# A change to a kernel

A Trainium2 kernel in raw Bass. Each change is traced through the code before it is run; then its result is given, and at the end why.

## The inputs

From the reference program:

~~~python
D_MODEL = 1024
BATCH = 1
SEQ = 512
DEPTH = 2
GRID_W = 64
CTX_LEN = 256
N_MOD = 9
D_FF = 2816
RMS_EPS = 1e-6
A_HEADS = 8
A_KV_HEADS = 2
A_HEAD_DIM = 64
WINDOW = 128
BLOCK = WINDOW
ROPE_BASE = 10000.0
B_HEADS = 4
B_DK = 64
B_DV = 128
B_GATE_RANK = 16
B_GATE_NORM = 16.0
B_CHUNK = 64
POOL_WINDOWS = (2, 4, 8, 16)
POOL_GROUP = D_MODEL // len(POOL_WINDOWS)
A_Q = A_HEADS * A_HEAD_DIM
A_KV = A_KV_HEADS * A_HEAD_DIM
B_QK = B_HEADS * B_DK
B_V = B_HEADS * B_DV
PROJ_SIZES = (A_Q, A_KV, A_KV, B_QK, B_QK, B_V, B_V, 2 * B_GATE_RANK)
PROJ_DIM = A_Q + 2 * A_KV + 2 * B_QK + 2 * B_V + 2 * B_GATE_RANK
MIX_OUT = A_Q + B_V
DEPTH_2 = 1
M_HEADS = 4
M_V_DIM = 128
M_QK_DIM = 64
M_CHUNK = 64
WINDOWS = (128, 512, 2048)
DILATIONS = (1, 4, 16)
ROT_DIM = A_HEAD_DIM // 4
ROPE_THETA = 500000.0
MIX_WIDTH = M_HEADS * M_V_DIM + A_HEADS * A_HEAD_DIM
IN_COLS = sum(IN_SPLITS)
HALF_STEP = 0.5
EPS = 1e-6
NEG_INF = -1e30
_drawn_inputs = setup_inputs
def setup_inputs(seed=0):
    out = dict(first_inputs(seed))
    for name, value in second_inputs(seed + 1).items():
        if name != "x":
            out[name + "_2"] = value
    return out
def setup_inputs(seed=0):
    import zlib
    import numpy as np
    out = dict(_drawn_inputs(seed))
    spreads = {}
    factors = {'b_mod': 3.782,
     'w_a2_f': 4.567,
     'b_a_f': 8.0,
     'w_a2_b': 3.524,
     'b_a_b': 8.0,
     'sink': 8.0,
     'gla_g': 7.691,
     'b_ada_2': 2.859,
     'g_ffn1_2': 8.0,
     'g_mix_2': 8.0,
     'g_q_2': 8.0,
     'g_k_2': 8.0,
     'g_mh_2': 64.0,
     'g_ffn2_2': 23.354,
     'g_final_2': 8.437}
    for name, (base, spread) in spreads.items():
        noise = np.random.default_rng([zlib.crc32(name.encode()), seed]).standard_normal(out[name].shape)
        drawn = base * np.exp(spread * noise) if base else spread * noise
        out[name] = jnp.asarray(drawn.astype(out[name].dtype))
    for name, factor in factors.items():
        out[name] = (out[name] * factor).astype(out[name].dtype)
    return out
~~~

## The kernel

This version passes the check below. Parts that the changes do not touch are left out, as marked.

~~~python
from collections import namedtuple
from contextlib import ExitStack
import numpy as np
import concourse.bass as bass
from concourse import mybir
F32 = mybir.dt.float32
F32R = mybir.dt.float32r
BF16 = mybir.dt.bfloat16
I32 = mybir.dt.int32
ALU = mybir.AluOpType
ACT = mybir.ActivationFunctionType
AXX = mybir.AxisListType.X
D = 1024
T = 512
TC = 256
W = T + TC
FF = 2816
NF = FF // 128
NRAW = 6
# ... lines 20 to 32 left out
AQ, AK, AV, GQ, GK, GV, GR, GZ = 0, 4, 5, 6, 8, 10, 14, 18
MQ, MK, MV, MO, MG, DQ, DK, DV = 0, 2, 4, 8, 12, 13, 17, 21
NIN2 = 25
Tok = namedtuple("Tok", "sem value")
NONE = Tok(None, 0)
class Sig:
    def __init__(self, sem):
        self.sem, self.n = sem, 0
    def next(self, by=1):
        self.n += by
        return Tok(self.sem, self.n)
class Eng:
    def __init__(self, e):
        self.e, self.passed = e, {}
    def wait_ge(self, sem, value):
        if value > self.passed.get(id(sem), 0):
            self.e.wait_ge(sem, value)
            self.passed[id(sem)] = value
class Step:
    def tensor(self, pe):
        pass
    def scalar(self, act):
        pass
    def vector(self, dve):
        pass
    def gpsimd(self, pool):
        pass
    def sync(self, sp):
        pass
# ... lines 62 to 65 left out
        self.src, self.slot = src, n % NRAW
        self.view = P.RAW[:, self.slot, :]
        self.landed = P.raw[self.slot].next(16)
        self.before, P.inslot[self.slot] = P.inslot[self.slot], self
        self.users = []
class LoadStep(Step):
    def __init__(self, ld):
        self.ld = ld
    def sync(self, sp):
        ld = self.ld
        if ld.before is not None:
# ... lines 77 to 91 stand in the diff
        ring.n += 1
        at = n % ring.size
        self.ld = ld
        self.hi, self.lo = ring.WH[:, at, :], ring.WL[:, at, :]
        self.before, ring.at[at] = ring.at.get(at), self
        self.hi_done, self.lo_done = P.s["w_hi"].next(), P.s["w_lo"].next()
        ld.users = [self.hi_done, self.lo_done]
        self.used = NONE
class Ring:
    def __init__(self, WH, WL, size):
        self.WH, self.WL, self.size, self.n, self.at = WH, WL, size, 0, {}
class Split(Step):
    def __init__(self, P, src, ring):
        self.load = LoadStep(Load(P, src))
        self.u = Unit(P, self.load.ld, ring)
    def sync(self, sp):
        self.load.sync(sp)
    def scalar(self, act):
        u = self.u
        act.wait_ge(*u.ld.landed)
        if u.before is not None:
            act.wait_ge(*u.before.used)
        act.e.activation(u.hi, u.ld.view, ACT.Copy).then_inc(u.hi_done.sem, 1)
    def vector(self, dve):
        u = self.u
        dve.wait_ge(*u.hi_done)
        dve.e.tensor_tensor(u.lo, u.ld.view, u.hi.bitcast(F32), ALU.subtract).then_inc(u.lo_done.sem, 1)
def dense(pe, out, u, ws, x, wide, first, last, done=NONE):
# ... lines 120 to 129 left out
class Consts(Step):
    def __init__(self, P):
        self.P = P
        for _ in range(3):
            self.landed = P.s["const"].next(16)
        P.consts = self.landed
        self.silu = [P.s["cond"].next() for _ in range(3)]
        P.cond = self.silu[-1]
    def sync(self, sp):
        P = self.P
        sp.e.dma_start(P.VT[:, :], P.a["vecs"]).then_inc(self.landed.sem, 16)
        sp.e.dma_start(P.K[:, :], P.a["consts"]).then_inc(self.landed.sem, 16)
        sp.e.dma_start(P.SEL6[:, :, :], P.a["sel6"]).then_inc(self.landed.sem, 16)
    def tensor(self, pe):
        pe.wait_ge(*self.landed)
    def vector(self, dve):
        dve.wait_ge(*self.landed)
    def gpsimd(self, pool):
        pool.wait_ge(*self.landed)
    def scalar(self, act):
# ... lines 150 to 164 stand in the diff
        self.done = P.s["sp_diag"].next()
    def vector(self, dve):
        P = self.P
        dve.wait_ge(*P.cond)
        dve.e.tensor_tensor(self.dst.rearrange("p (k n) -> p k n", n=128),
                            P.ID.rearrange("p (o n) -> p o n", o=1).broadcast_to([128, 8, 128]),
                            P.SC[:, :, self.cond:self.cond + 1].broadcast_to([128, 8, 128]), ALU.mult).then_inc(self.done.sem, 1)
class Spread(Step):
    def __init__(self, P, diag, half, bank, after=()):
        self.P, self.diag, self.bank, self.after = P, diag, bank, after
        self.dst = diag.dst[:, half * 512:(half + 1) * 512]
        self.summed, self.done = P.s["sp_mm"].next(), P.s["sp_out"].next()
    def tensor(self, pe):
        P = self.P
        for t in self.after:
            pe.wait_ge(*t)
        pe.wait_ge(*self.diag.done)
        pe.e.matmul(P.banks[self.bank], P.ONE, self.dst, start=True, stop=True).then_inc(self.summed.sem, 1)
    def scalar(self, act):
        act.wait_ge(*self.summed)
        act.e.activation(self.dst, self.P.banks[self.bank], ACT.Copy).then_inc(self.done.sem, 1)
class ModRow:
    def __init__(self, P, blk, row):
        self.P, self.blk, self.row = P, blk, row
        self.conds = [P.CC, P.CX] if blk == 0 and row < 5 else [P.CC]
        self.src = [P.a["w_modt"][blk, row * 8 + f] for f in range(8)]
        self.ld, self.dots = {}, []
class ModLoad(LoadStep):
    def __init__(self, r, f):
# ... lines 194 to 257 stand in the diff
                t = dve.e.scalar_tensor_tensor(R[:, 0, :], M, 1.0, g, ALU.add, ALU.mult)
            elif jj == 2 and blk == 1 and third == 1:
                t = dve.e.tensor_tensor(R[:, 2, :], M, P.vec("pool_scale", 0, 8), ALU.mult)
            elif jj == 2:
# ... lines 262 to 267 stand in the diff
        self.sq, self.add, self.free, self.ready = {}, {}, {}, {}
    def plan(self, k, ready):
        P = self.P
        self.free[k] = P.safree if k == 0 else P.sqfree[k % 2]
        self.ready[k] = ready
        self.sq[k] = P.s["sum_sq"].next()
        if k:
# ... lines 275 to 282 stand in the diff
        act.wait_ge(*self.free[k])
# ... lines 284 to 291 stand in the diff
            dve.wait_ge(*self.sq[j])
# ... lines 293 to 305 stand in the diff
        self.v, self.root = P.s["rs_dve"].next(), P.s["rs_act"].next()
        self.inv, self.half, self.prod, self.done = (P.s["rs_dve"].next() for _ in range(4))
    def scalar(self, act, R, V):
        act.wait_ge(*self.v)
        act.e.activation(R, V, ACT.Sqrt).then_inc(self.root.sem, 1)
    def vector(self, dve, R, V, ss, width):
        dve.wait_ge(*self.ready)
        dve.e.tensor_scalar(V, ss, 1.0 / width, EPS, ALU.mult, ALU.add).then_inc(self.v.sem, 1)
        dve.wait_ge(*self.root)
        dve.e.reciprocal(R, R).then_inc(self.inv.sem, 1)
        dve.wait_ge(*self.inv)
        dve.e.scalar_tensor_tensor(V, V, -0.5, R, ALU.mult, ALU.mult).then_inc(self.half.sem, 1)
        dve.wait_ge(*self.half)
# ... lines 319 to 351 stand in the diff
        self.hi, self.lo = {}, {}
    def x(self, k, c0):
        return (self.HH[:, k, :], self.HL[:, k, :]) if c0 == 0 else self.HC[:, k, :]
# ... lines 355 to 357 left out
class NormSplit(Step):
    def __init__(self, P, mi, segs, h, after):
        self.P, self.mi, self.segs, self.h, self.after = P, mi, segs, h, after
        self.rstd = P.rstd
        self.order = [(n, k) for n in range(len(segs)) for k in range(8)]
        self.free, self.scaled = {}, {}
        for at in self.order:
# ... lines 365 to 369 left out
        P.downfree = self.scaled[self.order[-1]]
# ... lines 371 to 375 left out
    def scalar(self, act):
        for t in self.after:
            act.wait_ge(*t)
        for n, k in self.order:
            c0, c1, j, t_, hh, hl = self.parts(n, k)
            act.wait_ge(*self.scaled[n, k])
            act.e.activation(hh, t_, ACT.Identity, bias=self.P.mod_b(self.mi, k, j)).then_inc(self.h.hi[k, c0].sem, 1)
    def vector(self, dve):
        P, h = self.P, self.h
# ... lines 385 to 391 left out
        dve.wait_ge(*self.rstd)
        dve.wait_ge(*P.modt[self.mi, 0])
        dve.wait_ge(*P.modt[self.mi, 1])
# ... lines 395 to 402 left out
class FinalNorm(Step):
    def __init__(self, P, gname, sums):
        self.P, self.gname, self.sums, self.rstd = P, gname, sums, P.rstd
        self.done = []
# ... lines 407 to 412 left out
        P.downfree = self.done[-1]
    def scalar(self, act):
        if self.sums:
            for k in range(8):
                self.sums.square(act, k)
    def vector(self, dve):
        P = self.P
        dve.wait_ge(*self.rstd)
# ... lines 421 to 426 left out
    def sync(self, sp):
        if not self.sums:
            for k in range(8):
                sp.wait_ge(*self.done[k])
                sp.e.dma_start(self.P.a["out"][:, k, :], self.P.XT[:, k, 0:T]).then_inc(self.P.stored.sem, 16)
            sp.wait_ge(*self.P.stored)
class Ffn:
    def __init__(self, P, ctx, mi, segs, h):
        self.P, self.mi, self.segs, self.h = P, mi, segs, h
# ... lines 436 to 438 left out
        sb = lambda n, s, dt: P.sb(ctx, P.name(n), s, dt)
        self.GH, self.GL = sb("GH", [128, self.NG, T], F32R), sb("GL", [128, self.NG, T], F32R)
        self.GC = sb("GC", [128, self.NG, 2 * TC], F32R) if two else None
        self.S = sb("S", [128, 2, self.w], F32)
# ... lines 443 to 451 left out
class Up(Step):
    def __init__(self, F, c, units):
        P = self.P = F.P
        self.F, self.c, self.units = F, c, units
        ns = len(F.segs)
        self.bank, self.free, self.done = {}, {}, {}
# ... lines 458 to 463 left out
        for at in order:
# ... lines 465 to 467 left out
        self.copy, self.add, self.silu, self.mul, self.hi, self.lo, self.sfree, self.sxfree = ({} for _ in range(8))
# ... lines 469 to 491 left out
        F, P = self.F, self.P
# ... lines 493 to 513 left out
        F, c = self.F, self.c
# ... lines 515 to 519 left out
    def scalar(self, act):
        F, P, c = self.F, self.P, self.c
        for q in range(2):
            for n in range(len(F.segs)):
# ... lines 524 to 536 left out
                else:
                    act.wait_ge(*self.mul[n])
                    act.wait_ge(*F.gfree.get(c - F.NG, NONE))
                    act.e.activation(gh, s, ACT.Copy).then_inc(self.hi[n].sem, 1)
    def vector(self, dve):
        F, P = self.F, self.P
        for q in range(2):
            for n in range(len(F.segs)):
# ... lines 545 to 551 left out
                if q:
# ... lines 553 to 556 left out
                    dve.e.tensor_tensor(s, s, F.SX[:, :] if n else out, ALU.mult).then_inc(self.mul[n].sem, 1)
# ... lines 558 to 560 left out
    def __init__(self, F, fs, units, sums=None):
        P = self.P = F.P
        self.F, self.fs, self.units, self.sums = F, fs, units, sums
        self.bank, self.free, self.done, self.evac = {}, {}, {}, {}
        self.ready = {(f, c0): F.gready[f, c0] for f in fs for c0, c1, j in F.segs}
# ... lines 566 to 579 left out
        P.downfree = F.dfree[b]
    def tensor(self, pe):
        F, P, fs = self.F, self.P, self.fs
# ... lines 583 to 593 left out
    def scalar(self, act):
        if self.sums:
            for d in range(8):
                self.sums.square(act, d)
    def vector(self, dve):
        F, P = self.F, self.P
# ... lines 600 to 613 left out
        self.P, self.h, self.banks, self.side = P, h, banks, side
        self.free = {b: NONE for b in banks}
# ... lines 616 to 629 left out
        self.free = pr.free[self.b]
        self.out = pr.P.banks[self.b]
        self.done = None
# ... lines 633 to 650 left out
class Evac(Step):
    def __init__(self, pr, p, dst, f, after=(), scale=1.0, bias=None, rows=None, XS=None):
        P = pr.P
        self.P, self.p, self.dst, self.f, self.after, self.scale, self.bias, self.rows = P, p, dst, f, after, scale, bias, rows
        self.ctx = p.c0 > 0
# ... lines 656 to 662 left out
        self.done = P.s["p_out"].next(self.n)
# ... lines 664 to 667 left out
    def scalar(self, act):
        p = self.p
        act.wait_ge(*p.done)
        src = p.out
        if self.ctx:
# ... lines 673 to 675 left out
            src = self.xs
# ... lines 677 to 692 left out
        P = self.P = pr.P
        self.x, self.ready, self.PR, self.RT, self.TMP, self.tables = x, ready, PR, RT, TMP, tables
        self.b, self.free = pr.sidebank()
        self.turned = P.s["side_mm"].next()
        self.sin, self.cos = P.s["rope"].next(), P.s["rope"].next()
        self.before = P.ropedone
        P.ropedone = self.done = P.s["rope"].next()
        pr.sidefree[self.b] = self.sin
    def tensor(self, pe):
        pe.wait_ge(*self.ready)
        pe.wait_ge(*self.free)
        pe.wait_ge(*self.tables)
        pe.e.matmul(self.P.banks[self.b], self.PR, self.x, start=True, stop=True).then_inc(self.turned.sem, 1)
# ... lines 706 to 716 left out
        P = self.P = pr.P
        self.src, self.n, self.dst, self.ready = src, n, dst, ready
        self.b, self.free = pr.sidebank()
        self.turned = P.vbfree[slot] = P.s["side_mm"].next()
        self.done = pr.sidefree[self.b] = P.s["turn"].next()
        P.turned = self.done
# ... lines 723 to 728 left out
    def vector(self, dve):
        dve.wait_ge(*self.turned)
        dve.e.tensor_copy(self.dst, self.P.banks[self.b][:, 0:self.n * 128].rearrange("p (n f) -> p n f", f=128)).then_inc(self.done.sem, 1)
class Halves(Step):
    def __init__(self, pr, VB, VV, pair, ready):
        P = self.P = pr.P
        self.VB, self.VV, self.pair, self.ready = VB, VV, pair, ready
        self.bank, self.turned, self.done = [], [], []
# ... lines 737 to 742 left out
        P.vbfree[0] = P.vbfree[1] = self.turned[2]
        P.turned = self.done[2]
# ... lines 745 to 762 left out
    def __init__(self, P, name, pairs, after=()):
        self.pairs, self.after = pairs, after
        for _ in pairs:
            self.landed = P.s[name].next(16)
    def gpsimd(self, pool):
        for t in self.after:
            pool.wait_ge(*t)
        for tile, src in self.pairs:
            pool.e.dma_start(tile, src).then_inc(self.landed.sem, 16)
class CopyTable(Step):
    def __init__(self, P, dst, src, landed):
        self.dst, self.src, self.landed = dst, src, landed
        self.done = P.s["table"].next()
    def scalar(self, act):
        act.wait_ge(*self.landed)
        act.e.activation(self.dst, self.src, ACT.Copy).then_inc(self.done.sem, 1)
class MixSplit(Step):
    def __init__(self, P, MIX, MH, ML, ready):
        self.MIX, self.MH, self.ML, self.ready = MIX, MH, ML, ready
        self.hi = [P.s["m_hi"].next() for _ in range(8)]
        self.lo = [P.s["m_lo"].next() for _ in range(8)]
# ... lines 784 to 795 left out
        self.P, self.mi, self.ms, self.d, self.u, self.sums = P, mi, ms, d, unit, sums
        self.b = d % 3
        self.free = bfree.get(self.b, NONE)
        self.done = unit.used = P.s["group"].next()
        self.evac = bfree[self.b] = P.s["out_add"].next()
        sums.plan(d, self.evac)
        P.downfree = NONE
# ... lines 803 to 812 left out
    def scalar(self, act):
        self.sums.square(act, self.d)
    def vector(self, dve):
        P = self.P
# ... lines 817 to 821 left out
class PoolH(Step):
    def __init__(self, P, mi, H, TT, PAD, after):
        self.P, self.mi, self.H, self.TT, self.PAD, self.after = P, mi, H, TT, PAD, after
        self.rstd = P.rstd
        self.zero = [P.s["pool_z"].next() for _ in range(2)]
        self.mul = [P.s["n_mul"].next() for _ in range(8)]
        self.h = [P.s["n_hi"].next() for _ in range(8)]
        P.downfree = self.mul[-1]
    def scalar(self, act):
        for t in self.after:
            act.wait_ge(*t)
        for k in range(8):
            act.wait_ge(*self.mul[k])
            act.e.activation(self.H[:, k, self.PAD:self.PAD + T], self.TT[:, k % 2, :], ACT.Identity,
                             bias=self.P.mod_b(self.mi, k)).then_inc(self.h[k].sem, 1)
    def vector(self, dve):
        P = self.P
# ... lines 839 to 852 left out
        self.P, self.ph, self.g, self.tiles, self.landed = P, ph, g, tiles, landed
# ... lines 854 to 857 left out
        self.free = [bfree.get(b, NONE) for b in self.bank]
        self.done = [P.s["group"].next() for _ in range(2)]
        plfree[g] = self.done[1]
    def tensor(self, pe):
        P, PL, WP = self.P, self.tiles["PL"], self.tiles["WP"]
# ... lines 863 to 879 left out
        S, i = P2, 1
# ... lines 881 to 901 left out
        self.P, self.mi, self.grp, self.o, self.sums = P, mi, grp, o, sums
# ... lines 903 to 905 left out
    def scalar(self, act):
        self.sums.square(act, self.k)
    def vector(self, dve):
        P = self.P
# ... lines 910 to 916 left out
        self.P, self.QA, self.KA, self.VA, self.MIX = P, QA, KA, VA, MIX
        self.IDB, self.ML = CB[:, 0:128], CB[:, 128:384]
        sb = lambda n, s: P.sb(ctx, P.name(n), s, F32)
        self.PP, self.PT, self.ON = sb("P", [128, 2, 640]), sb("PT", [128, 3, 640]), sb("ON", [128, 2, 512])
        self.MX, self.NM, self.DEN, self.ES = (sb(n, [128, 2, 8]) for n in ("MX", "NM", "DEN", "ES"))
        self.SK, self.NSK, self.SD = sb("SK", [128, 8]), sb("NSK", [128, 8]), sb("SD", [8, 8])
# ... lines 923 to 935 left out
    def tensor(self, pe):
        pe.wait_ge(*self.diag)
        P = self.w.P
        pe.e.matmul(P.banks[6][:, 0:8], P.ONE[0:8, :], self.w.SD[:, :], start=True, stop=True).then_inc(self.spread.sem, 1)
# ... lines 940 to 1178 left out
    def __init__(self, g, d, p):
        self.g, self.d, self.p, self.ready = g, d, p, g.gate[d, p]
        self.done = g.P.s["gla_dve"].next()
        g.scan[d, p] = self
# ... lines 1183 to 1205 left out
    def __init__(self, g, d):
        self.g, self.d, self.q = g, d, g.exps[d]
        self.done = self.q.tq = g.P.s["gla_dve"].next()
    def vector(self, dve):
        g = self.g
        dve.wait_ge(*self.q.exp)
        dve.e.scalar_tensor_tensor(g.QT[:, self.d, :, :], g.GQt[:, :, :], 0.125, g.E, ALU.mult, ALU.mult).then_inc(self.done.sem, 1)
class GlaK(Step):
    def __init__(self, g, d):
        self.g, self.d, self.q = g, d, g.exps[d]
        self.exp = self.q.kexp = g.P.s["gla_act"].next()
    def scalar(self, act):
        g = self.g
        act.wait_ge(*self.q.tq)
        act.e.activation(g.E, g.GN[self.d][:, :, 0:T], ACT.Exp, scale=0.0625).then_inc(self.exp.sem, 1)
class GlaKMul(Step):
    def __init__(self, g, d):
        self.g, self.d, self.q = g, d, g.exps[d]
        self.done = self.q.tk = g.P.s["gla_dve"].next()
    def vector(self, dve):
        g = self.g
        dve.wait_ge(*self.q.kexp)
        dve.e.tensor_tensor(g.KT[:, self.d, :, :], g.GKt[:, :, 0:T], g.E, ALU.mult).then_inc(self.done.sem, 1)
# ... lines 1229 to 1244 left out
    def __init__(self, g, d):
        self.g, self.ready = g, g.ended
        self.done = g.endexp = g.P.s["gla_act"].next()
    def scalar(self, act):
        act.wait_ge(*self.ready)
        act.e.activation(self.g.KE[:, :, :], self.g.KE[:, :, :], ACT.Exp, scale=0.0625).then_inc(self.done.sem, 1)
class GlaKE(Step):
    def __init__(self, g, d):
        self.g, self.ready = g, g.endexp
        self.done = g.kedone = g.P.s["gla_dve"].next()
    def vector(self, dve):
        g = self.g
        dve.wait_ge(*self.ready)
        dve.e.tensor_tensor(g.KE[:, :, :], g.KE[:, :, :], g.GKt[:, :, :], ALU.mult).then_inc(self.done.sem, 1)
# ... lines 1259 to 1357 left out
    def __init__(self, g, c):
        self.g, self.c = g, c
        self.done = g.P.s["gla_mm"].next()
        g.outs[c] = self
# ... lines 1362 to 1488 left out
    def __init__(self, SQ, RS, TM, RT, PR, landed, gained):
        self.SQ, self.RS, self.TM, self.RT, self.PR, self.landed, self.gained = SQ, RS, TM, RT, PR, landed, gained
        self.sqfree = self.rsfree = self.tmpfree = NONE
class QGain(Step):
    def __init__(self, P, GQ8, after):
        self.P, self.GQ8, self.after = P, GQ8, after
        self.done = P.s["rope"].next()
    def vector(self, dve):
        for t in self.after:
            dve.wait_ge(*t)
        dve.e.tensor_scalar(self.GQ8, self.P.vec("g_q_2"), 0.125, None, ALU.mult).then_inc(self.done.sem, 1)
# ... lines 1500 to 1530 left out
    def __init__(self, m):
        self.m = m
        self.t = [m.P.s["ml_act"].next() for _ in range(6)]
        m.gates = self.t[4:6]
# ... lines 1535 to 1583 left out
    def scalar(self, act):
        m, ab = self.m, self.m.EM[:, self.d, :]
        act.wait_ge(*self.sc.t[4])
        act.e.activation(ab, ab, ACT.Exp, scale=-1.0).then_inc(self.em.sem, 1)
# ... lines 1588 to 1665 left out
class MlSum(Step):
# ... lines 1667 to 1672 left out
    def tensor(self, pe):
# ... lines 1674 to 1683 left out
        pe.e.matmul(m.P.banks[3][0:36, full], m.OH[:, 35 - c:71 - c], a, start=n == 0, stop=True,
                    skip_group_check=n > 0).then_inc(self.done.sem, 1)
# ... lines 1686 to 1712 left out
    def scalar(self, act):
        m, d = self.m, self.d
        act.wait_ge(*self.last)
        act.e.activation(m.U[:, d, :], m.P.banks[3][32 * d:32 * d + 4, :], ACT.Abs).then_inc(self.abs.sem, 1)
# ... lines 1717 to 1723 left out
class MlQuot(Step):
# ... lines 1725 to 1732 left out
    def tensor(self, pe):
        m, h = self.m, self.h
        for d in range(2):
            pe.wait_ge(*m.comb[d])
            pe.wait_ge(*self.free[d])
            pe.e.matmul(m.P.banks[1 + d], m.SEL[:, h, :], m.U[:, d, :], start=True, stop=True).then_inc(self.spread[d].sem, 1)
    def vector(self, dve):
        m, h = self.m, self.h
        for d in range(2):
            x = m.NUM[:, d * 4 + h, :]
            dve.wait_ge(*self.spread[d])
# ... lines 1744 to 1748 left out
class MlSquare(Step):
# ... lines 1750 to 1756 left out
    def scalar(self, act):
# ... lines 1758 to 1760 left out
        act.e.activation(m.A[:, h, :], m.NUM[:, h, :], ACT.Square).then_inc(self.sq.sem, 1)
    def tensor(self, pe):
        m, h = self.m, self.h
        pe.wait_ge(*self.sq)
        for t in self.qkfree:
            pe.wait_ge(*t)
        pe.e.matmul(m.P.banks[0][0:4, :], m.OH[:, 35 - h:39 - h], m.A[:, h, :], start=h == 0, stop=True,
                    skip_group_check=h > 0).then_inc(self.sum.sem, 1)
class MlNewton(Step):
    def __init__(self, m):
        self.m = m
        self.newton = m.newton = Newton(m.P, m.sqsum)
    def scalar(self, act):
        self.newton.scalar(act, self.m.U[:, 0, :], self.m.MG[:, 0, :])
    def vector(self, dve):
        self.newton.vector(dve, self.m.U[:, 0, :], self.m.MG[:, 0, :], self.m.P.banks[0][0:4, :], 128)
class MlOut(Step):
# ... lines 1778 to 1784 left out
    def tensor(self, pe):
        m, h = self.m, self.h
        pe.wait_ge(*m.newton.done)
        pe.wait_ge(*self.free)
        pe.e.matmul(m.P.banks[self.b], m.SEL[:, h, :], m.U[:, 0, :], start=True, stop=True).then_inc(self.spread.sem, 1)
    def vector(self, dve):
        m, h = self.m, self.h
        x = m.NUM[:, h, :]
        dve.wait_ge(*self.spread)
# ... lines 1794 to 1807 left out
class DilCount(Step):
    def __init__(self, w, v):
        self.w, self.v, self.sc = w, v, w.score[v]
        self.done = w.P.s["dil_cnt"].next()
        w.count[v] = self
    def vector(self, dve):
# ... lines 1814 to 1819 left out
        dve.e.scalar_tensor_tensor(x, x, 1.0, w.CM[:, o:o + 512], ALU.mult, ALU.mult,
                                   accum_out=w.DEN[:, s, sc.hs:sc.hs + 1]).then_inc(self.done.sem, 1)
class DilScore(Step):
# ... lines 1823 to 1833 left out
    def tensor(self, pe):
# ... lines 1835 to 1841 left out
        pe.e.matmul(b, w.CB[:, 0:128], w.CB[:, 128 + o:128 + o + 512], start=False, stop=True,
                    skip_group_check=True).then_inc(self.scored.sem, 1)
# ... lines 1844 to 1849 left out
    def scalar(self, act):
# ... lines 1851 to 1854 left out
        act.e.activation(w.PP[:, self.u % 3, :], w.P.banks[4 + self.u % 2], ACT.Exp,
                         bias=w.NM[:, s, self.hs:self.hs + 1]).then_inc(self.exp.sem, 1)
# ... lines 1857 to 1908 left out
class DilOut(Step):
# ... lines 1910 to 1915 left out
    def tensor(self, pe):
        w, P = self.w, self.w.P
        pe.wait_ge(*self.pv.normed)
# ... lines 1919 to 1928 left out
    def __init__(self, after):
        self.after = list(after)
    def tensor(self, pe):
        for t in self.after:
            pe.wait_ge(*t)
    def scalar(self, act):
        for t in self.after:
            act.wait_ge(*t)
    def vector(self, dve):
        for t in self.after:
            dve.wait_ge(*t)
    def gpsimd(self, pool):
        for t in self.after:
            pool.wait_ge(*t)
class Sems(dict):
    def __init__(self, nc, ctx):
        super().__init__()
        self.nc, self.ctx = nc, ctx
# ... lines 1947 to 1949 left out
class Program:
    def __init__(self, nc, ctx, a):
# ... lines 1952 to 1957 left out
        self.wide = [ctx.enter_context(nc.psum_tensor(f"ps{i}", [128, 1024], F32)) for i in range(4)]
# ... lines 1959 to 1976 left out
        self.SQ = self.sb(ctx, "SQ", [128, 2, W], F32)
        self.SA = self.sb(ctx, "SA", [128, W], F32)
# ... lines 1979 to 1985 stand in the diff
        self.units = None
        self.spread = self.spread_x = NONE
    def sb(self, ctx, name, shape, dt):
        return ctx.enter_context(self.nc.sbuf_tensor(name, shape, dt))
# ... lines 1990 to 2002 left out
    def add(self, step):
        self.steps.append(step)
        return step
# ... lines 2006 to 2013 left out
    def row_jobs(self, blk, rows):
        return [(r, f) for r in (ModRow(self, blk, row) for row in rows) for f in range(8)]
# ... lines 2016 to 2024 stand in the diff
        at = 0
        for j, job in enumerate(jobs):
# ... lines 2027 to 2037 left out
            at += 1
            ahead = self.split(main[at][0]) if at < len(main) else (self.split(following) if following else None)
            if more:
                self.add(ModLoad(*more))
# ... lines 2042 to 2072 stand in the diff
        with self.scope() as ctx:
# ... lines 2074 to 2080 stand in the diff
                return ([wi[c], wi[NF + c]], lambda units: self.add(Up(F, c, units)))
            def down(fs):
                def run(units):
# ... lines 2084 to 2086 left out
            if rows and not early:
                diag = self.add(Diag(self, 2 if blk == 2 else 0, self.CC[:, :]))
                halves = [(diag, i) for i in range(2)]
            early, extra = self.row_jobs(blk, early), self.row_jobs(blk, rows)
# ... lines 2091 to 2100 left out
            self.stage_of(jobs, following)
        return [self.over]
    def spread_half(self, diag, half):
# ... lines 2104 to 2110 stand in the diff
    def follow(self, lag, g):
        next(g)
        lag.append(g)
# ... lines 2114 to 2152 left out
    def mixer_pool(self, mi, after, following):
# ... lines 2154 to 2156 left out
        with self.scope() as ctx:
            self.units = self.split(following)
            sb = lambda n, s: self.sb(ctx, self.name(n), s, F32)
            hp = sb("H", [128, 8, w])
            tiles = {n: sb(n, [128, 2, w]) for n in ("P2", "P4", "P8")}
            tiles["PL"], tiles["CNT"], tiles["WP"] = sb("PL", [128, 2, 2, T]), sb("CNT", [128, 4, T]), sb("WP", [128, 4, 2, 256])
# ... lines 2163 to 2169 stand in the diff
            for g in range(4):
                grp = self.add(PoolGroup(self, ph, g, tiles, load.landed, plfree, bfree))
                for x in late:
                    for o in range(2):
                        self.add(PoolAdd(self, mi, x, o, bfree, sums))
                late = [grp]
            for o in range(2):
                last = self.add(PoolAdd(self, mi, grp, o, bfree, sums))
# ... lines 2178 to 2357 left out
    def mlstm(self, m):
# ... lines 2359 to 2369 left out
        before = None
        for h in range(4):
            self.add(MlMask(m, h))
            for j in range(4):
# ... lines 2374 to 2379 left out
                before = x
                yield
        for d in range(2):
            last = self.add(MlSum(m, before, d))
# ... lines 2384 to 2410 left out
    def plan(self):
        a = self.a
        X, XC = [(0, T, 0)], [(0, T, 0), (T, W, 1)]
        first = lambda w: [w[0], w[NF]]
# ... lines 2415 to 2426 stand in the diff
        over = self.ffn(3, X, a["ffn1_wi"][1], a["ffn1_wo"][1], over, None, 1, (3, 4, 5, 6, 7, 8))
        over = self.mixer_pool(4, over, first(a["ffn2_wi"][1]))
        over = self.ffn(5, X, a["ffn2_wi"][1], a["ffn2_wo"][1], over, first(a["w_gu1_2"]), 2, (0, 1, 2))
        self.final_norm("final_g", True)
        over = self.ffn(6, X, a["w_gu1_2"], a["w_down1_2"], over, [a["w_in_2"][MG], a["w_in_2"][DQ]],
                        2, (3, 4, 5, 6, 7, 8))
        over = self.mixer_hybrid(7, over, first(a["w_gu2_2"]))
        self.ffn(8, X, a["w_gu2_2"], a["w_down2_2"], over, None)
        self.final_norm("g_final_2", False)
    def emit(self):
        block = self.ctx.enter_context(self.nc.Block())
        @block.sync
        def _(eng):
            sp = Eng(eng)
# ... lines 2441 to 2443 left out
        def _(eng):
# ... lines 2445 to 2448 left out
        def _(eng):
# ... lines 2450 to 2453 left out
        def _(eng):
# ... lines 2455 to 2458 left out
        def _(eng):
# ... lines 2460 to 2534 left out
def arrange(i):
    f = {}
    vecs = []
    for name, n in VEC:
# ... lines 2539 to 2552 left out
        vecs.append(v)
    f["vecs"] = np.ascontiguousarray(np.concatenate(vecs, axis=1))
# ... lines 2555 to 2562 stand in the diff
    for n in ("ffn1_wo", "ffn2_wo"):
        f[n] = i[n].reshape(2, NF, 128, D)
# ... lines 2565 to 2602 left out
~~~

## The check

Each version is built for the chip and then run in the instruction-level simulator with its race detector on. The run must end, and the outputs must be finite and agree with the reference within bounds. A version can fail by a data race, a semaphore race, a deadlock, NaN or inf, wrong values, a read of memory that it has not written, or a refusal by the build. The simulator fills memory that was never written with NaN and refuses most reads of bytes that still belong to an earlier tile.

## Change 1, to the kernel above

~~~diff
--- before.py
+++ after.py
@@ -77,15 +77,16 @@
             for t in ld.before.users:
                 sp.wait_ge(*t)
         sp.e.dma_start(ld.view, ld.src).then_inc(ld.landed.sem, 16)
-class LoadByAct(Step):
-    def __init__(self, ld):
-        self.ld = ld
-    def scalar(self, act):
-        ld = self.ld
-        if ld.before is not None:
-            for t in ld.before.users:
-                act.wait_ge(*t)
-        act.e.dma_start(ld.view, ld.src).then_inc(ld.landed.sem, 16)
+class Staged(Step):
+    def __init__(self, P, name, view, src, by_act):
+        self.view, self.src, self.by_act = view, src, by_act
+        self.landed = P.s[name].next(16)
+    def sync(self, sp):
+        if not self.by_act:
+            sp.e.dma_start(self.view, self.src).then_inc(self.landed.sem, 16)
+    def scalar(self, act):
+        if self.by_act:
+            act.e.dma_start(self.view, self.src).then_inc(self.landed.sem, 16)
 class Unit:
     def __init__(self, P, ld, ring):
         n = ring.n
@@ -150,15 +151,6 @@
         act.wait_ge(*self.landed)
         for i, n in enumerate(("c", "c_ctx", "c_2")):
             act.e.activation(self.P.SC[:, :, i], self.P.vec(n, 0, 8), ACT.Silu).then_inc(self.silu[i].sem, 1)
-class LoadX(Step):
-    def __init__(self, P):
-        self.P = P
-        for _ in range(2):
-            P.x_in = self.landed = P.s["x_in"].next(16)
-    def scalar(self, act):
-        P = self.P
-        act.e.dma_start(P.XT[:, :, 0:T], P.a["x_in"]).then_inc(self.landed.sem, 16)
-        act.e.dma_start(P.XT[:, :, T:W], P.a["ctx_in"]).then_inc(self.landed.sem, 16)
 class Diag(Step):
     def __init__(self, P, cond, dst):
         self.P, self.cond, self.dst = P, cond, dst
@@ -194,64 +186,61 @@
         r.ld[f] = Load(r.P, r.src[f])
         super().__init__(r.ld[f])
 class ModDot(Step):
-    def __init__(self, r, f):
-        self.r, self.f, self.P = r, f, r.P
-        self.free = r.P.dotfree[r.row % 2]
-        self.before = r.P.dotted
-        self.spread = [r.P.spread, r.P.spread_x]
-        self.dump = r.P.DUMP[:, :]
-        self.done = [r.P.s["mod_dot"].next() for _ in r.conds]
-        r.P.dotted = self.done[-1]
-        r.dots.append(self.done[-1])
-        r.ld[f].users = [self.done[-1]]
-    def vector(self, dve):
-        P, r, f = self.P, self.r, self.f
-        dve.wait_ge(*r.ld[f].landed)
+    def __init__(self, P, row, f, view, landed, conds):
+        self.P, self.row, self.f, self.view, self.landed, self.conds = P, row, f, view, landed, conds
+        self.free = P.dotfree[row % 2]
+        self.before = P.dotted
+        self.spread = [P.spread, P.spread_x]
+        self.dump = P.DUMP[:, :]
+        self.done = [P.s["mod_dot"].next() for _ in conds]
+        P.dotted = self.done[-1]
+    def vector(self, dve):
+        dve.wait_ge(*self.landed)
         dve.wait_ge(*self.free)
         dve.wait_ge(*self.before)
-        for j, tile in enumerate(r.conds):
+        for j, tile in enumerate(self.conds):
             dve.wait_ge(*self.spread[j])
             if j:
                 dve.wait_ge(*self.done[0])
-            dve.e.scalar_tensor_tensor(self.dump, r.ld[f].view, 1.0, tile[:, :], ALU.mult, ALU.mult,
-                                       accum_out=P.DOT[:, r.row % 2, j, f:f + 1]).then_inc(self.done[j].sem, 1)
+            dve.e.scalar_tensor_tensor(self.dump, self.view, 1.0, tile[:, :], ALU.mult, ALU.mult,
+                                       accum_out=self.P.DOT[:, self.row % 2, j, self.f:self.f + 1]).then_inc(self.done[j].sem, 1)
 class ModMul(Step):
-    def __init__(self, P, ld, row, k):
-        self.P, self.ld, self.row, self.k = P, ld, row, k
+    def __init__(self, P, k, view, landed, nf):
+        self.P, self.k, self.view, self.landed, self.nf = P, k, view, landed, nf
         self.done = P.s["mod_mm"].next()
-        ld.users = [self.done]
     def tensor(self, pe):
         P, k = self.P, self.k
-        pe.wait_ge(*self.ld.landed)
+        pe.wait_ge(*self.landed)
         pe.wait_ge(*P.cond)
-        for f in range(8):
-            o = self.row * 16 + 2 * f
-            m = pe.e.matmul(P.banks[7][:, o:o + 2], self.ld.view[:, f * 128:(f + 1) * 128], P.SC[:, k, 0:2],
-                            start=k == 0 and f == 0 and self.row == 0, stop=True, skip_group_check=True)
+        for f in range(self.nf):
+            m = pe.e.matmul(P.banks[7][:, 2 * f:2 * f + 2], self.view[:, f * 128:(f + 1) * 128], P.SC[:, k, 0:2],
+                            start=k == 0 and f == 0, stop=True, skip_group_check=True)
         m.then_inc(self.done.sem, 1)
 class ModDone(Step):
-    def __init__(self, P, blk, row, nc, done, first=False):
-        self.P, self.blk, self.row, self.done, self.first = P, blk, row, done, first
+    def __init__(self, P, blk, row, nc, done, nf=0, mul=NONE):
+        self.P, self.blk, self.row, self.done, self.nf, self.mul = P, blk, row, done, nf, mul
         self.third, self.jj = row // 3, row % 3
         self.i = 3 * blk + self.third
         self.sums, self.ders = [], []
         for _ in range(nc):
+            if nf:
+                P.s["mod"].next()
             self.sums.append(P.s["mod"].next())
-            if first:
-                P.mod_read = self.sums[-1]
             self.ders.append(P.s["mod"].next() if self.jj else None)
-        if not first:
-            P.dotfree[row % 2] = self.sums[-1]
+        P.dotfree[row % 2] = self.sums[-1]
         P.modt[self.i, self.jj] = self.ders[-1] or self.sums[-1]
     def vector(self, dve):
         P, jj, third, blk, row = self.P, self.jj, self.third, self.blk, self.row
         bias = P.vec("b_mod" if blk < 2 else "b_ada_2", (blk if blk < 2 else 0) * 72 + 8 * row, 8)
         g = P.vec("norm_g", 24 * blk + 8 * third, 8) if blk < 2 else P.vec(("g_ffn1_2", "g_mix_2", "g_ffn2_2")[third], 0, 8)
         dve.wait_ge(*self.done)
+        dve.wait_ge(*self.mul)
         for j in range(len(self.sums)):
-            pv = P.banks[7][:, row * 16 + j:row * 16 + 16:2] if self.first else P.DOT[:, row % 2, j, :]
+            nf = self.nf
             M, R = P.MOD[:, self.i, j, 8 * jj:8 * jj + 8], P.DER[:, self.i, :, 8 * j:8 * j + 8]
-            dve.e.tensor_tensor(M, pv, bias, ALU.add).then_inc(self.sums[j].sem, 1)
+            if nf:
+                dve.e.tensor_tensor(M[:, 0:nf], P.banks[7][:, j:2 * nf:2], bias[:, 0:nf], ALU.add).then_inc(self.sums[j].sem, 1)
+            dve.e.tensor_tensor(M[:, nf:8], P.DOT[:, row % 2, j, nf:8], bias[:, nf:8], ALU.add).then_inc(self.sums[j].sem, 1)
             if jj:
                 dve.wait_ge(*self.sums[j])
             if jj == 1:
@@ -262,6 +251,14 @@
                 t = dve.e.tensor_scalar(R[:, 2, :], M, 1.0 if third == 1 else 0.5, None, ALU.mult)
             if jj:
                 t.then_inc(self.ders[j].sem, 1)
+class Root(Step):
+    def __init__(self, P):
+        self.P, self.before = P, P.rooted
+        P.rooted = self.done = P.s["root"].next()
+    def scalar(self, act):
+        P = self.P
+        act.wait_ge(*self.before)
+        act.e.activation(P.ROOT[:, 0:1], P.EPSC[0:6, :], ACT.Sqrt).then_inc(self.done.sem, 1)
 class Sums:
     def __init__(self, P, w):
         self.P, self.w = P, w
@@ -275,8 +272,7 @@
             self.add[k] = P.sqfree[k % 2] = P.s["sum_add"].next()
             P.sat = self.add[k]
         if k == 7:
-            self.before, self.root = P.rooted, P.s["root"].next()
-            P.rooted = self.root
+            self.root = Root(P)
     def square(self, act, k):
         P, w = self.P, self.w
         act.wait_ge(*self.ready[k])
@@ -284,8 +280,7 @@
         dst = P.SA[:, 0:w] if k == 0 else P.SQ[:, k % 2, 0:w]
         act.e.activation(dst, P.XT[:, k, 0:w], ACT.Square).then_inc(self.sq[k].sem, 1)
         if k == 7:
-            act.wait_ge(*self.before)
-            act.e.activation(P.ROOT[:, 0:1], P.EPSC[0:6, :], ACT.Sqrt).then_inc(self.root.sem, 1)
+            self.root.scalar(act)
     def late(self, dve, k):
         for j in ([k - 1] if k > 1 else []) + ([k] if k == 7 else []):
             P, w = self.P, self.w
@@ -293,13 +288,27 @@
             dve.wait_ge(*(self.add[j - 1] if j > 1 else self.sq[0]))
             dve.e.tensor_tensor(P.SA[:, 0:w], P.SA[:, 0:w], P.SQ[:, j % 2, 0:w], ALU.add).then_inc(self.add[j].sem, 1)
 class SumX(Step):
-    def __init__(self, P, k, sums):
-        self.k, self.sums = k, sums
-        sums.plan(k, P.x_in)
-    def scalar(self, act):
-        self.sums.square(act, self.k)
-    def vector(self, dve):
-        self.sums.late(dve, self.k)
+    def __init__(self, P, k, landed):
+        self.P, self.k, self.landed = P, k, landed
+        self.free = P.xadd[k - 2] if k > 2 else (P.xadd[0] if k else NONE)
+        self.sq = P.s["sum_sq"].next()
+        self.last = P.xadd[k - 1] if k else NONE
+        P.xadd[k] = P.s["x_add"].next() if k else self.sq
+        P.sat = P.xadd[k]
+        if k:
+            P.sqfree[k % 2] = P.xadd[k]
+    def scalar(self, act):
+        P, k = self.P, self.k
+        for t in self.landed:
+            act.wait_ge(*t)
+        act.wait_ge(*self.free)
+        act.e.activation(P.SQ[:, k % 2, :] if k else P.SA[:, :], P.XT[:, k, :], ACT.Square).then_inc(self.sq.sem, 1)
+    def gpsimd(self, pool):
+        P, k = self.P, self.k
+        if k:
+            pool.wait_ge(*self.sq)
+            pool.wait_ge(*self.last)
+            pool.e.tensor_tensor(P.SA[:, :], P.SA[:, :], P.SQ[:, k % 2, :], ALU.add).then_inc(P.xadd[k].sem, 1)
 class Newton:
     def __init__(self, P, ss_ready):
         self.ready = ss_ready
@@ -319,33 +328,38 @@
         dve.e.tensor_tensor(V, V, R, ALU.mult).then_inc(self.prod.sem, 1)
         dve.wait_ge(*self.prod)
         dve.e.scalar_tensor_tensor(R, V, 1.5, R, ALU.add, ALU.mult).then_inc(self.done.sem, 1)
-class Rstd(Step):
+class RstdSum(Step):
     def __init__(self, P, nq):
         self.P, self.nq = P, nq
-        self.sat, self.read, self.free = P.sat, P.mod_read, P.downfree
+        self.sat = P.sat
         self.summed = P.safree = P.s["rs_sum"].next()
         self.newton = Newton(P, self.summed)
-        P.rstd = self.done = P.s["rs_row"].next()
+        P.factor = self.newton.done
     def tensor(self, pe):
         P = self.P
         out = P.banks[7][0:6, 256:384]
         pe.wait_ge(*self.sat)
-        pe.wait_ge(*self.read)
         for q in range(self.nq):
             m = pe.e.matmul(out, P.Z11[:, 5 - q:11 - q], P.SA[:, q * 128:(q + 1) * 128], start=q == 0, stop=True,
                             skip_group_check=q > 0)
         m.then_inc(self.summed.sem, 1)
-        pe.wait_ge(*self.newton.done)
+    def scalar(self, act):
+        self.newton.scalar(act, self.P.R6[:, 0:128], self.P.R6[:, 128:256])
+    def vector(self, dve):
+        P = self.P
+        self.newton.vector(dve, P.R6[:, 0:128], P.R6[:, 128:256], P.banks[7][0:6, 256:384], 1024)
+class RstdSpread(Step):
+    def __init__(self, P, nq):
+        self.P, self.nq, self.ready, self.free = P, nq, P.factor, P.downfree
+        P.rstd = self.done = P.s["rs_row"].next()
+    def tensor(self, pe):
+        P = self.P
+        pe.wait_ge(*self.ready)
         pe.wait_ge(*self.free)
         for q in range(self.nq):
             m = pe.e.matmul(P.banks[4 + q // 4][:, (q % 4) * 128:(q % 4) * 128 + 128], P.SEL6[:, q, :],
                             P.R6[:, 0:128], start=True, stop=True)
         m.then_inc(self.done.sem, 1)
-    def scalar(self, act):
-        self.newton.scalar(act, self.P.R6[:, 0:128], self.P.R6[:, 128:256])
-    def vector(self, dve):
-        P = self.P
-        self.newton.vector(dve, P.R6[:, 0:128], P.R6[:, 128:256], P.banks[7][0:6, 256:384], 1024)
 class H:
     def __init__(self, HH, HL, HC):
         self.HH, self.HL, self.HC = HH, HL, HC
@@ -1979,7 +1993,7 @@
         self.R6 = self.sb(ctx, "R6", [6, 256], F32)
         self.SEL6 = self.sb(ctx, "SEL6", [6, 6, 128], F32)
         self.safree, self.sqfree, self.sat = NONE, [NONE, NONE], NONE
-        self.mod_read, self.modt, self.rstd, self.downfree = NONE, {}, NONE, NONE
+        self.xadd, self.modt, self.rstd, self.downfree = {}, {}, NONE, NONE
         self.dotfree, self.dotted = [NONE, NONE], NONE
         self.ropedone = self.turned = NONE
         self.vbfree = {0: NONE, 1: NONE}
@@ -2016,9 +2030,10 @@
     def row(self, r, f):
         if f not in r.ld:
             self.add(ModLoad(r, f))
-        self.add(ModDot(r, f))
+        dot = self.add(ModDot(self, r.row, f, r.ld[f].view, r.ld[f].landed, r.conds))
+        r.ld[f].users = [dot.done[-1]]
         if f == 7:
-            self.add(ModDone(self, r.blk, r.row, len(r.conds), r.dots[-1]))
+            self.add(ModDone(self, r.blk, r.row, len(r.conds), dot.done[-1]))
     def stage_of(self, jobs, following):
         main = [j for j in jobs if isinstance(j[0], list)]
         units, self.units = self.units or self.split(main[0][0]), None
@@ -2042,31 +2057,60 @@
             job[1](units)
             units = ahead
         self.units = units
-    def mod_first(self):
-        lds = {(row, k): Load(self, self.a["w_mod"][row, k]) for row in range(2) for k in range(8)}
-        muls = []
-        for i, (row, k) in enumerate(lds):
-            self.add((LoadByAct if i % 2 else LoadStep)(lds[row, k]))
-            if i == 5:
-                self.add(LoadX(self))
-            muls.append((row, k))
-            if i > 4:
-                self.add(ModMul(self, lds[muls[0]], *muls.pop(0)))
-        while muls:
-            last = self.add(ModMul(self, lds[muls[0]], *muls.pop(0)))
-        return last
-    def first_sums(self, last):
-        sums = Sums(self, W)
-        for k in range(8):
-            self.add(SumX(self, k, sums))
-        for row in range(2):
-            self.add(ModDone(self, 0, row, 2, last.done, first=True))
+    def start(self):
+        a, nf = self.a, 6
+        with ExitStack() as ctx:
+            self.DUMP = self.sb(ctx, "DUMP0", [128, D], BF16)
+            MU, ST = self.sb(ctx, "MU", [128, 8, nf * 128], F32), self.sb(ctx, "STG", [128, 10, D], F32)
+            muls = {k: MU[:, k, :] for k in range(8)}
+            feats = [(0, 6), (0, 7)] + [(1, f) for f in range(8)]
+            dots = {at: ST[:, i, :] for i, at in enumerate(feats)}
+            x = []
+            def load_mul(k, by_act):
+                muls[k] = muls[k], self.add(Staged(self, f"mul{k}", muls[k], a["w_mod"][k], by_act)).landed
+            def load_dot(i, by_act):
+                at = feats[i]
+                dots[at] = dots[at], self.add(Staged(self, f"dot{i}", dots[at], a["w_modt"][0, at[0] * 8 + at[1]], by_act)).landed
+            load_mul(0, False)
+            x.append(self.add(Staged(self, "x_in", self.XT[:, :, 0:T], a["x_in"], True)).landed)
+            load_mul(1, False)
+            load_dot(0, True)
+            load_mul(2, False)
+            x.append(self.add(Staged(self, "ctx_in", self.XT[:, :, T:W], a["ctx_in"], True)).landed)
+            for i in range(1, 10):
+                load_dot(i, i % 2 == 0 or i == 9)
+                if i < 6:
+                    load_mul(i + 2, False)
+            mul = lambda k: self.add(ModMul(self, k, *muls[k], nf)).done
+            for k in range(2):
+                mul(k)
+            diag = [self.add(Diag(self, n, t[:, :])) for n, t in enumerate((self.CC, self.CX))]
+            self.spread, self.spread_x = ([self.add(Spread(self, diag[n], i, 2 * n + i)) for i in range(2)][1].done for n in range(2))
+            for k in range(8):
+                self.add(SumX(self, k, x))
+            self.add(Root(self))
+            for i, (row, f) in enumerate(feats):
+                dot = self.add(ModDot(self, row, f, *dots[row, f], [self.CC, self.CX])).done[-1]
+                if i < 6:
+                    muled = mul(i + 2)
+                if i == 1:
+                    first = dot
+                if i == 6:
+                    self.add(RstdSum(self, W // 128))
+            self.add(RstdSpread(self, W // 128))
+            self.add(ModDone(self, 0, 0, 2, first, nf, muled))
+            self.add(ModDone(self, 0, 1, 2, dot))
+            return [muled, dot]
+    def rstd_of(self, nq):
+        self.add(RstdSum(self, nq))
+        self.add(RstdSpread(self, nq))
     def norm_tiles(self, ctx, two):
         sb = lambda n, s: self.sb(ctx, self.name(n), s, F32R)
         return H(sb("HH", [128, 8, T]), sb("HL", [128, 8, T]), sb("HC", [128, 8, 2 * TC]) if two else None)
-    def norm_split(self, ctx, mi, segs, after):
+    def norm_split(self, ctx, mi, segs, after, ready=False):
         h = self.norm_tiles(ctx, len(segs) == 2)
-        self.add(Rstd(self, segs[-1][1] // 128))
+        if not ready:
+            self.rstd_of(segs[-1][1] // 128)
         self.add(NormSplit(self, mi, segs, h, after))
         return h
     def ffn(self, mi, segs, wi, wo, after, following, blk=None, rows=(), early=()):
@@ -2074,7 +2118,7 @@
             self.DUMP = self.sb(ctx, self.name("DUMP"), [128, D], BF16)
             if rows and not early:
                 self.CC = self.sb(ctx, self.name("CC"), [128, D], F32)
-            F = Ffn(self, ctx, mi, segs, self.norm_split(ctx, mi, segs, after))
+            F = Ffn(self, ctx, mi, segs, self.norm_split(ctx, mi, segs, after, ready=bool(early)))
             sums = Sums(self, F.w)
             groups = [[0, 1], [2, 3]] + [list(range(i, i + 3)) for i in range(4, NF, 3)]
             def up(c):
@@ -2104,7 +2148,7 @@
         step = self.add(Spread(self, diag, half, 7, [self.spread] if half else [self.rstd]))
         self.spread = step.done
     def final_norm(self, gname, again):
-        self.add(Rstd(self, T // 128))
+        self.rstd_of(T // 128)
         self.add(FinalNorm(self, gname, Sums(self, T) if again else None))
     def advance(self, lag):
         lag[:] = [g for g in lag if next(g, "end") != "end"]
@@ -2163,7 +2207,7 @@
             load = self.add(PoolLoad(self, "pool_in", [(tiles["CNT"][:, :, :], a["pool_cnt"]),
                                                        (tiles["WP"][:, :, :, :], a["pool_w"])], after))
             TT = sb("TN", [128, 2, T])
-            self.add(Rstd(self, T // 128))
+            self.rstd_of(T // 128)
             ph = self.add(PoolH(self, mi, hp, TT, PAD, after))
             sums = Sums(self, T)
             plfree, bfree, late = {}, {}, []
@@ -2415,12 +2459,9 @@
         self.add(Consts(self))
         with self.scope() as sc:
             self.CC, self.CX = (self.sb(sc, self.name(n), [128, D], F32) for n in ("CC", "CX"))
-            last = self.mod_first()
-            diag = [self.add(Diag(self, n, t[:, :])) for n, t in enumerate((self.CC, self.CX))]
-            self.spread, self.spread_x = ([self.add(Spread(self, diag[n], i, 2 * n + i)) for i in range(2)][1].done for n in range(2))
-            self.first_sums(last)
+            over = self.start()
             self.units = self.split(first(a["ffn1_wi"][0]))
-            over = self.ffn(0, XC, a["ffn1_wi"][0], a["ffn1_wo"][0], [], [a["w_in"][GZ], a["w_in"][AV]],
+            over = self.ffn(0, XC, a["ffn1_wi"][0], a["ffn1_wo"][0], over, [a["w_in"][GZ], a["w_in"][AV]],
                             0, (3, 4, 5, 6, 7, 8), (2,))
         over = self.mixer_ab(1, over, first(a["ffn2_wi"][0]))
         over = self.ffn(2, X, a["ffn2_wi"][0], a["ffn2_wo"][0], over, first(a["ffn1_wi"][1]), 1, (0, 1, 2))
@@ -2555,8 +2596,7 @@
     tr = lambda x: np.ascontiguousarray(x[0].T.reshape(8, 128, -1).transpose(1, 0, 2))
     f["x_in"] = tr(i["x"])
     f["ctx_in"] = tr(i["ctx"])
-    w = i["w_mod"][0][:, 0:2 * D].reshape(8, 128, 2, D)
-    f["w_mod"] = np.ascontiguousarray(w.transpose(2, 0, 1, 3))
+    f["w_mod"] = np.ascontiguousarray(i["w_mod"][0][:, 0:768].reshape(8, 128, 768))
     f["w_modt"] = np.stack([w.T.reshape(72, 128, D) for w in (i["w_mod"][0], i["w_mod"][1], i["w_ada_2"][0])])
     for n in ("ffn1_wi", "ffn2_wi"):
         f[n] = np.stack([cols(i[n][l]) for l in range(2)])
~~~

### Trace

1. The diff, in order.
 - `LoadByAct` goes. `Staged` adds one DMA per named semaphore, issued by SP or ACT.
 - `LoadX` goes; `x_in` and `ctx_in` become `Staged`.
 - `ModDot` takes view, landed token and conds directly (DOT, DUMP, `mod_dot`).
 - `ModMul` writes bank 7 columns 0:12 with `nf` = 6.
 - `ModDone` joins features 0:nf from PSUM with DOT nf:8 and adds an increment of `mod`.
 - `Root` is factored out.
 - `SumX` moves its adds to GpSimd (SA, SQ, `x_add`).
 - `Rstd` splits into `RstdSum` (bank 7) and `RstdSpread` (banks 4, 5), and the `mod_read` wait goes.
 - `start` replaces `mod_first` and `first_sums`, with tiles DUMP0, MU, STG.
 - `norm_split` gains `ready`; ffn 0 receives `over`; host `w_mod` becomes [8, 128, 768].

2. Host data and shapes. `[:, 0:768].reshape(8, 128, 768)` puts row k*128+p at [k, p], and `a["w_mod"][k]` is [128, 768], which matches `MU[:, k, :]`. The matmul takes columns f*128..f*128+127 for f = 0..5 against `SC[:, k, 0:2]`, the same contraction as before. Features 6 and 7 of row 0 and all eight of row 1 come from `w_modt[0, row*8+f]`, ten tiles for the ten slots of STG. The split is complete: 6 + 10 = 16.

3. Are all tiles loaded before use? `load_mul` runs for 0, 1, 2, then i = 1..5 gives 3..7. `load_dot` runs for 0, then 1..9. In `muls[k] = muls[k], ...` the view is evaluated before the tuple replaces it, so both DMA and consumer get the view. Each semaphore has one DMA and one target of 16, and each consumer waits for 16, the full count the Trainium skill (DMA: Bandwidth & Descriptors) requires for landed data.

4. Bank 7 accumulation. `start=k == 0 and f == 0` clears the bits once. For k = 0, columns 2:12 find bits clear and overwrite; k = 1..7 add. Could `RstdSum`, with `start=q == 0` in the same bank, break that sum? It is added at i == 6, while mul(2)..mul(7) are added at i = 0..5. MATMULs run in program order on TensorE, so the clear comes after the last addend. Columns 0:12 are read afterwards by `ModDone`; the Trainium skill (PSUM) says the clear touches bits and leaves the data, and 256:384 is disjoint. The sums survive.

5. The removed `pe.wait_ge(*self.read)`. Can `ModDone` on VectorE read bank 7 while TensorE writes it? VectorE order is ModDot 0..6, `RstdSum.vector`, ModDot 7..9, both `ModDone`. Newton begins with `dve.wait_ge(*self.ready)` on `summed`, incremented by the last bank 7 matmul. TensorE next writes banks 4 and 5 in `RstdSpread`. Any later write waits for split activations, which need NormSplit's vector work, itself behind `modt[0, 0]`, the last bank 7 reader's token, and `modt[0, 1]`. The old wait is replaced by these.

6. Counts of `mod`. Row 0: j = 0 takes 1 and sums = 2; j = 1 takes 3 and sums = 4. The vector code increments twice per j when nf = 6. Row 1 (jj = 1): 5 sums, 6 ders, 7 sums, 8 ders, with one TT per sum. `banks[7][:, 1:12:2]` has 6 elements, as has `bias[:, 0:6]`; each TT has one PSUM input. For nf = 0 the second TT covers 0:8. `first` is the dot token of i = 1 (row 0, f = 7), and `dot` that of i = 9. The counts agree.

7. `SumX`. k = 0: ACT squares into SA. k = 1: slot 1, Pool waits sq(1) and sq(0), adds, x_add = 1. k = 2: slot 0, `free` = xadd[0], and slot 0 had no earlier user. k = 3: `free` = xadd[1], the reader of slot 1. k = 7: `free` = xadd[5]. Do two Pool adds on SA race? Each waits on the preceding add through `self.last`, and each core works on its own partitions. Pool reads only SBUF, fp32, which is legal. `P.sat` is xadd[7]; `RstdSum` waits on it before reading SA. The next Sums gets `safree` = summed, and `NormSplit` gets `sqfree` = xadd[6], xadd[7]. Closed in both directions.

8. Do the queues cycle? ACT: silu, DMAs, four Spread copies, SumX, Root, then Newton's Sqrt awaiting v. VectorE: two Diag, seven ModDots, then Newton awaiting `summed`. TensorE: mul 0, mul 1, Spreads awaiting Diag, mul 2..7, RstdSum awaiting Pool. Pool waits only on ACT squares, which precede the Sqrt. The staged DMAs have no waits. No cycle appears.

9. CC and CX are filled by Diag and Spread before ModDot, which waits `spread[j]`; `P.spread` is set before the ModDots are built. DUMP0 is rewritten by each dot behind `before` and `done[0]`. Root writes ROOT behind `before`.

10. Reuse of MU and STG. They close when `start` returns, and ffn 0 allocates DUMP, HH, HL, HC and more there. `over` is [muled, dot]: the last reader of MU on TensorE and the last of STG. `NormSplit.scalar` waits for both. VectorE writes of NormSplit follow `rstd` and both `modt` tokens; `ModDone` row 0 waits `mul`, row 1 the last dot, so VectorE is past both too. The DUMP of the early ModDot for row 2 is the first tile, bf16 of 2048 bytes like DUMP0, and its only writer waits `P.dotted`. The weight splits of `self.units` go to RAW and the rings, which are not in this scope. `start` uses an `ExitStack` instead of `self.scope()`, whose body is left out; the explicit tokens carry the order.

11. Space. MU 24576 + STG 40960 + DUMP0 2048 = 67584 bytes. ffn 0 in the same place has H tiles of 49152, DUMP 2048, S 6144 and GH/GL/GC at 6144 per group slot; groups of three need at least three slots, 18432, already 75776. The peak does not grow.

12. `RstdSum`/`RstdSpread` elsewhere follow each other directly. `P.factor` is Newton's done, the spread waits it and `downfree`. R6 is rewritten only after a later `summed`, behind the earlier spread in TensorE order. `ready=bool(early)` is true for ffn 0 alone, where `start` made six columns, W // 128 = 6. XT reads by VectorE follow rstd, hence both x loads.

13. Weighing. The riskiest new access is `ModDone` reading bank 7 columns 0:12 after `RstdSum` has started another group there; it is closed by `if i == 6` after the last mul and by `dve.wait_ge(*self.ready)`. Next is the reuse of MU and STG, closed by `return [muled, dot]`. Left-out lines (scope, semaphore total) leave some doubt. The forecast is a pass.

Verdict before the run: it passes the check (chance of passing: 84 in 100).

### Result

The version passed the check.

## Why change 1 passed

A near version failed with a data race:

~~~text
RaceCondition: Single-core race (core 0)
WRITE(RAW) without proper synchronization with prior op READ(RAW) which is PE instruction #1, but this WRITE is only synchronized with PE instructions through #0. The current op is SDMA packets on HWDGE queue of SP (qSPDynamicHW) engines 0,1,2,3,4,5,6,7,8,9,10,11,12,13,14,15 (#15 on engine 0).
Prior Instruction I-1858 :  PE Matmult wait:S[s_cond]>=3 out=[dt.float32@ps3_set+512:[[1024, 128], [1, 2]]] in=[dt.float32@SC_set:[[24, 128], [1, 2]], dt.float32@RAW_set:[[6144, 128], [1, 128]]] start_tensor_calc=True stop_tensor_calc=True tile_size=(128, 128) tile_position=(0, 0) 
[cut]
~~~

From that version to this one:

~~~diff
--- before.py
+++ after.py
@@ -2062,9 +2062,8 @@
         with ExitStack() as ctx:
             self.DUMP = self.sb(ctx, "DUMP0", [128, D], BF16)
-            ST = self.sb(ctx, "STG", [128, 10, D], F32)
-            muls = {k: (self.RAW[:, k, 0:nf * 128] if k < NRAW else ST[:, 8 + k - NRAW, 0:nf * 128]) for k in range(8)}
-            SD = self.sb(ctx, "STD", [128, 2, D], F32)
+            MU, ST = self.sb(ctx, "MU", [128, 8, nf * 128], F32), self.sb(ctx, "STG", [128, 10, D], F32)
+            muls = {k: MU[:, k, :] for k in range(8)}
             feats = [(0, 6), (0, 7)] + [(1, f) for f in range(8)]
-            dots = {at: (ST[:, i, :] if i < 8 else SD[:, i - 8, :]) for i, at in enumerate(feats)}
+            dots = {at: ST[:, i, :] for i, at in enumerate(feats)}
             x = []
             def load_mul(k, by_act):
~~~

The change drops the `Load` bookkeeping for the first modulation weights. `Staged` issues its DMA with no wait, sets no `P.inslot` and leaves no `users`. It is therefore safe only where nobody else reuses its destination unguarded. `muls = {k: MU[:, k, :] for k in range(8)}` gives all eight weight blocks their own tile, so the first feed-forward loads find RAW unused, and their missing `before` is truthful.

The near version put blocks 0 to 5 in `self.RAW[:, k, 0:nf * 128]`. The next `LoadStep` sees `ld.before is not None` as false and waits for no matmul. The message shows this: an SP-queue DMA writes what a PE Matmult read, synchronised only through PE #0. The Matmult reads `RAW_set` with no offset and writes two columns at `ps3_set+512`, which is bank 7, so it is likely `ModMul` k = 0, f = 0. The writer is likely the first weight load of `self.split(first(a["ffn1_wi"][0]))`; the message names only its queue. The rule comes from the code: a RAW slot is protected only through `inslot` and `users`.

MU's own later reuse is held by `return [muled, dot]`, passed to ffn 0 as `over` and awaited in `NormSplit.scalar`, and on VectorE by the `modt` waits.

On a chip. No chip run of this version is shown, and a pass in the simulator leaves that open.

The trace in hindsight. The forecast was right. Step 10 decided it: weight splits go to RAW, "which are not in this scope", and `over` guards the reuse of MU and STG. It did not say that `Staged` bypasses `inslot`, the hazard the near version met, and step 13 ranked bank 7 first.

Step 8 is false in "Pool waits only on ACT squares": Pool also waits on the constants' `landed`, and from k = 2 on its own previous add through `self.last`. No cycle follows.

Step 6 is false in "each TT has one PSUM input": the TT that reads `DOT` has none, so each has at most one. The legality it argues still holds.

The sums of 67584 and 75776 bytes recount correctly. Step 10 could not read the omitted `scope` body and relied on the tokens, and step 11 inferred at least three group slots from the groups of three, as the line that sets `NG` is not printed. The pass settles, for the checker, the doubts about scope and semaphore total.

To carry over. When a DMA stops using a buffer pool's load object, check whether its destination is still a pool slot: the pool's next load waits only for users recorded there. If it moved to a private tile, check who waits before that space is reused.
